# A change to a kernel

A Trainium2 kernel in raw Bass. Each change is traced through the code before it is run; then its result is given, and at the end why.

## The inputs

From the reference program:

~~~python
D_MODEL = 1024
BATCH = 1
SEQ = 256
DEPTH = 2
RMS_EPS = 1e-6
D_FF = 2816
SSD_WIDTH = D_MODEL
SSD_HEADDIM = 64
SSD_HEADS = SSD_WIDTH // SSD_HEADDIM
SSD_GROUPS = 2
SSD_HPG = SSD_HEADS // SSD_GROUPS
SSD_STATE = 128
SSD_CONV = 5
SSD_CHUNK = 128
SSD_XBC = SSD_WIDTH + 2 * SSD_GROUPS * SSD_STATE
MLA_HEADS = 8
MLA_Q_LORA = D_MODEL // 4
MLA_KV_LORA = D_MODEL // 8
MLA_NOPE = 64
MLA_ROPE = 32
MLA_QK = MLA_NOPE + MLA_ROPE
MLA_V = 64
MLA_WIDTH = MLA_HEADS * MLA_V
ROPE_BASE = 10000.0
ATTN_BLOCK = 128
CONV_WIDTH = D_MODEL // 2
CONV_GROUPS = 8
CONV_K = 3
D_MIX = SSD_WIDTH + MLA_WIDTH + CONV_WIDTH
IN_SIZES = (SSD_WIDTH, SSD_XBC, 2 * SSD_HEADS, MLA_Q_LORA, MLA_KV_LORA, MLA_ROPE, CONV_WIDTH, CONV_WIDTH, CONV_WIDTH)
D_IN = SSD_WIDTH + SSD_XBC + 2 * SSD_HEADS + MLA_Q_LORA + MLA_KV_LORA + MLA_ROPE + 3 * CONV_WIDTH
A_HEADS = 8
A_HEAD_DIM = 64
A_V_DIM = 2 * A_HEAD_DIM
A_WIDTH = A_HEADS * A_V_DIM
B_HEADS = 8
B_QK_DIM = 64
B_V_DIM = 128
CHUNK = 64
def setup_inputs(seed=0):
    out = dict(first_inputs(seed))
    for name, value in second_inputs(seed + 1).items():
        if name != "x":
            out[name + "_2"] = value
    return out
def setup_inputs(seed=0):
    import zlib
    import numpy as np
    out = dict(_drawn_inputs(seed))
    spreads = {}
    factors = {'mla_q_head_norm': 2.903,
     'norm_g_2': 7.29,
     'q_norm_g_2': 8.0,
     'k_norm_g_2': 8.0,
     'lambda_qk_2': 4.959,
     'attn_norm_g_2': 8.0,
     'conv_b_2': 31.373,
     'igate_b_2': 64.0,
     'mlstm_norm_g_2': 8.0}
    for name, (base, spread) in spreads.items():
        noise = np.random.default_rng([zlib.crc32(name.encode()), seed]).standard_normal(out[name].shape)
        drawn = base * np.exp(spread * noise) if base else spread * noise
        out[name] = __import__('jax').numpy.asarray(drawn.astype(out[name].dtype))
    for name, factor in factors.items():
        out[name] = (out[name] * factor).astype(out[name].dtype)
    return out
~~~

## The kernel

This version passes the check below. Parts that the changes do not touch are left out, as marked.

~~~python
from contextlib import ExitStack
import concourse.bass as bass
import numpy as np
from concourse import mybir
F32 = mybir.dt.float32
F32R = mybir.dt.float32r
I32 = mybir.dt.int32
ALU = mybir.AluOpType
ACT = mybir.ActivationFunctionType
AX = mybir.AxisListType
D = 1024
S = 256
# ... lines 13 to 19 left out
ON_PE = set(("warm block flip rows cn_a cn_b qkt sc pt pv cum ex xs btk cbm state fin seg apply ift chain qkf msc mse mn "
# ... lines 21 to 38 left out
    at, out = 0, {}
# ... lines 40 to 47 left out
def constants():
    i = np.arange(128)
    le = (i[:, None] <= i[None, :]).astype(np.float32)
    ge = (i[:, None] >= i[None, :]).astype(np.float32)
    eye = np.eye(128, dtype=np.float32)
    blk = (i[:, None] // 64 == i[None, :] // 64).astype(np.float32)
    neg = np.where(i[None, :] <= i[:, None], 0.0, -1e30).astype(np.float32)
    mk = np.concatenate([np.zeros((128, 128), np.float32), neg, neg], 1)
    f32 = np.float32
    inv1 = (f32(10000.0) ** (-np.arange(16, dtype=f32) / f32(16))).astype(f32)
    inv2 = (f32(10000.0) ** (-np.arange(0, 64, 2, dtype=f32) / f32(64))).astype(f32)
    inv = np.broadcast_to(np.concatenate([inv1, inv2])[None], (128, 48))
    c = np.concatenate([eye, le, ge, le - eye, ge - eye, blk, neg, np.ones((128, 128), f32), mk, inv], 1)
    g = np.zeros((128, 128), np.float32)
# ... lines 62 to 64 left out
    fwd = np.where(i[:, None] <= i[None, :], 0.0, -1e30).astype(np.float32)
    bwd = np.where(i[:, None] >= i[None, :], 0.0, -1e30).astype(np.float32)
    pick = np.zeros((128, 2, 16), np.float32)
    for p in range(0, 128, 32):
# ... lines 69 to 74 stand in the diff
        self.sems, self.count, self.value = {}, {}, {}
        self.known = False
    def sem(self, name):
        if name not in self.sems:
# ... lines 79 to 86 left out
    def up(self, name, *keys):
        return self._step(name, 1, keys)
    def landed(self, name, *keys):
        return self._step(name, 16, keys)
    def at(self, name, key):
        if self.known:
            return self.sem(name), self.value[name, key]
        return self.sem(name), 1
# ... lines 95 to 102 left out
    def wait_ge(self, sem, value):
        if self.met.get(id(sem), 0) < value:
            self.eng.wait_ge(sem, value)
            self.met[id(sem)] = value
# ... lines 107 to 109 left out
    def then_inc(self, sem, n):
        return self
    def wait_ge(self, sem, value):
        return self
# ... lines 114 to 118 left out
    def __init__(self, key, name, l, ks, step, c0, w, kind, src, pairs=None, after=()):
        self.key, self.name, self.l, self.c0, self.w = key, name, l, c0, w
        self.kind, self.src, self.pairs, self.after = kind, src, pairs, after
        self.parts = [ks[at:at + step] for at in range(0, len(ks), step)]
        self.pair = None
        self.blocks = []
# ... lines 125 to 134 stand in the diff
    "flip_u": "P35 A60 V86", "tail": "V62", "evict_gate": "V125", "silu": "A106", "gscale": "V113", "evict_up": "V125", "hsplit": "A106 V122",
    "evict_down": "V181", "evict_sm": "A124", "evict_z": "A63", "evict_uq": "A96", "evict_ukv": "A113", "evict_xbc": "V162",
    "evict_ch": "V116", "evict_pr": "V93", "evict_yc": "V130", "evict_wout": "V98", "evict_if": "A50", "ift": "P20 V108",
    "chain0": "V22 A26", "chain1": "V168", "chain2": "V169", "chain3": "V51", "chain4": "P45 V159", "chain5": "V88",
    "chain6": "A42 V87", "chain7": "P22 A37", "lam0": "V44 A24", "lam1": "V16", "hconv": "A59 V136", "hconv_silu": "A84",
    "rope2": "V105", "hq_sq": "A94", "hq_sum": "V140 G427", "hq_rope": "V444", "hq_norm": "V110", "qkf": "P45 A54", "msc": "P98",
# ... lines 141 to 146 left out
TABLE = {
    "decay0": "exp", "decay3": "log", "ex": "exp", "sc": "exp", "seg": "exp", "cn_a": "sqrt", "conv_silu": "silu",
# ... lines 149 to 153 left out
TAKES = {name: 1 for name in ("flip_x flip_lat flip_mo flip_ys flip_hb flip_oa flip_u rows cn_a cn_b qkt sc pt cum ex xs btk "
                              "cbm state fin seg ift chain4 chain7 qkf mse mn at av").split()}
TAKES.update({"as": 2, "msc": 2})
FREES = {"seg": "A", "as": "V"}
HOP = {"P": 25, "A": 6, "V": 1, "G": 80}
LEAD = {
# ... lines 160 to 162 left out
    "mix": {
        "qk": 230, "mla_head": 360, "rope1": -50, "decay": -20, "states": 140, "segment": 30, "finish": -100, "flips": 300,
        "conv": 100, "conv2": 60, "evicted": 300, "sums": -100, "kpe": 30, "skip": -20, "heads": 250, "lat": 20, "cn": -10,
# ... lines 166 to 184 left out
class Order:
    def __init__(self, stages):
# ... lines 187 to 189 left out
        self.at = {e: 0 for e in "PAVG"}
        self.ends, self.split_ends, self.owed, self.table = {}, {j: 0 for j in range(NSPLIT)}, [], None
# ... lines 192 to 195 left out
        self.add("tbanks", (4, 5, 6, 7))
# ... lines 197 to 234 left out
        self.ends[phase] = since
# ... lines 236 to 447 left out
    def mix(self, i, l):
# ... lines 449 to 468 left out
        def decay():
            yield "evict", ("sm", i)
            for x in range(4):
                yield [("decay", i, x)]
# ... lines 473 to 480 stand in the diff
        def conv(g):
            yield "evict", ("xbc", i, g)
            for c in range(4):
                yield [("conv", i, g, c)]
            yield [("conv_silu", i, g)]
        def qk(t):
# ... lines 487 to 490 left out
            for name in ("qk_sq", "qk_sum", "qk_norm", "qk_rope"):
                yield [(name, i, t)]
        def mla_head(h):
            if h == 4:
                yield "mo_a", i, 0
# ... lines 496 to 503 left out
            yield [("pv", i, h)]
            if h == 3:
                yield [("mo_a", i, 0)]
# ... lines 507 to 513 stand in the diff
            yield [("tbanks", (0, 1, 3)), ("heads", i)]
# ... lines 515 to 521 stand in the diff
            yield [("flip", "mo", i, c, 2) for c in (8, 10)]
        def states():
            yield "heads", i
            yield "conv_silu", i, 1
            yield "conv_silu", i, 0
            for t in range(2):
                yield [("xs", i, t, c) for c in (0, 4)]
            self.go(skip())
            yield "conv_silu", i, 2
            yield [("btk", i), ("cbm", i)]
            yield [("state_x", i, 1)]
            yield [("state", i, 1, g) for g in range(2)] + [("state_x", i, 0)]
            yield [("fin", i, 0, g) for g in range(2)]
            yield [("state", i, 0, g) for g in range(2)]
            yield [("fin", i, 1, g) for g in range(2)]
            yield "mo_a", i, 1
# ... lines 538 to 543 left out
        def skip():
            yield "state_x", i, 0
            for t in range(2):
                yield [("skip", i, t)]
            for t in range(2):
                yield "fin", i, t, 1
                yield [("mid", i, t)]
        def segment(n):
            g, t, q = n // 8, n // 4 % 2, n % 4
            yield [("seg", i, n)]
            if n:
                yield "apply", i, n - 1
            if g and q == 0:
                yield "fin_y", i, t, 0
            yield [("apply", i, n)]
            if n < 14:
                self.go(segment(n + 2))
        def finish(t, g):
            yield "apply", i, 8 * g + 4 * t + 3
            yield "mid", i, t
            yield "evict", ("z", i, g)
            yield [("fin_y", i, t, g)]
            yield [("fin_var", i, t, g)]
# ... lines 567 to 729 left out
class Kernel:
    def __init__(self, nc, ctx, io, order):
        self.nc, self.ctx, self.io = nc, ctx, io
        self.sig = Signals(nc, ctx)
        self.order = order
        self.blocks, self.lins = order.blocks, order.lins
        self.w_at, at = [], 0
        for lin, kk, _, _ in self.blocks:
# ... lines 738 to 754 left out
        used, self.slot, self.before = [-NRAW] * NRAW, [], []
# ... lines 756 to 771 left out
    def turned(self, name):
        self.XT[name, SHIFT], _ = self.arena(name + "S", [128, 8, S], SHIFT, F32R, base=self.top)
        self.XT[name, 0] = self.fixed(name, [128, 8, S], F32R)
        self.top += SHIFT
    def arena(self, name, shape, at, dt=F32, base=None):
# ... lines 777 to 782 left out
    def allocate(self):
# ... lines 784 to 808 left out
        self.JUNK, _ = self.arena("JUNK", [128, 512], 4096, mybir.dt.bfloat16, base=self.xn_at)
# ... lines 810 to 814 left out
        self.EYER, self.TO, self.FROM = self.R[:, 0:128], self.R[:, 384:400], self.R[:, 400:416]
        self.CUT = self.R[:, 128:384].rearrange("p (d s) -> p d s", d=2)
        self.PS = [self.ctx.enter_context(self.nc.psum_tensor(f"bank{i}", [128, 512], F32)) for i in range(8)]
        mk = lambda n, s, a, dt=F32, base=None: self.arena(n, s, a, dt, base)
# ... lines 819 to 822 left out
        self.QTQ, _ = mk("QTQ", [96, 8, S], 0)
        self.QTK, _ = mk("QTK", [96, 8, S], 16384)
# ... lines 825 to 828 left out
        p1 = m
        self.SM, m = mk("SM", [128, 2, 448], m)
        self.MV, m = mk("MV", [128, 2, 512], m)
        p3 = m
        self.QKX, _ = mk("QKX", [128, 3104], m)
        self.QK, m = mk("QK", [128, 2, 16, 96], m)
        p2 = m
# ... lines 836 to 841 stand in the diff
        self.EX, m = mk("EX", [128, 128], m)
        self.RBC, m = mk("RBC", [128, 2, S], m)
        self.CH, m = mk("CHC", [128, 4, S], m)
        self.RS, _ = mk("RS", [128, S], m)
# ... lines 846 to 850 left out
        self.MO, x = mk("MO", [128, 2, 512], 28672)
        assert x <= 32768
        self.MOQ, x = mk("MOQ", [128, 2, 512], p2)
        self.SQ1, _ = mk("SQ1", [128, 1536], 8192)
# ... lines 855 to 861 stand in the diff
        assert x <= xc
        self.XK, x = mk("XK", [128, 2, D], xc)
        self.CB, x = mk("CB", [128, 2, 2, 128], x)
        assert x <= xc + 10240
        self.YT, _ = mk("YT", [128, 2, D], 0, base=self.xn_at)
# ... lines 867 to 870 left out
        self.IFT, _ = mk("IFT", [16, S], x)
        self.PT2, h = mk("PT2", [128, 2, 384], h)
        self.T2, _ = mk("T2", [128, 2, 2, 2, 64], h)
# ... lines 874 to 879 left out
        self.VA, _ = mk("VA", [128, 2, D], h)
        self.BX, h = mk("BX", [128, 8, 260], h)
        self.HTB, _ = mk("HTB", [128, 4096], h, F32R)
        self.BC, h = mk("BC", [128, 8, S], h)
        self.VB, h = mk("VB", [128, 2, 8, 130], h)
        self.GB, _ = mk("GB", [128, 2, D], h)
# ... lines 886 to 889 left out
        self.GA, _ = mk("GA", [128, 2, D], h)
        self.BZ, h = mk("BZ", [128, 2, D], h)
        self.SQB, _ = mk("SQB", [128, 2, D], h)
        self.E2, h = mk("E2", [128, 3, 384], h)
        self.G2, h = mk("G2", [128, 5, S], h)
        self.SQ, _ = mk("SQ", [128, 2, D], 0, base=self.xn_at)
        self.POS, _ = mk("POS", [128, 4], 6016, I32, base=self.xn_at)
        self.BLANK, _ = mk("BLANK", [128, 256], 0, base=self.xn_at)
    def col(self, name, l, i=0, n=1):
        at = COL_AT[name, l] + i
        return self.COL[:, at:at + n]
    def row(self, name, l, n):
        at = ROW_AT[name, l]
# ... lines 903 to 925 left out
    def left(self, src, i=None):
# ... lines 927 to 934 left out
        if src in ("y", "mo", "ys", "cn"):
# ... lines 936 to 971 left out
class PE:
    def __init__(self, k, e):
        self.k, self.e, self.w = k, e, Waits(e)
        self.up, self.at, self.now = k.sig.up, k.sig.at, k.sig.now
# ... lines 976 to 988 left out
    def tbanks(self, banks):
# ... lines 990 to 1002 left out
    def mm(self, out, lhs, rhs, start, stop):
        return self.e.matmul(out, lhs, rhs, start=start, stop=stop, skip_group_check=True)
# ... lines 1005 to 1011 left out
        for _ in range(n):
            m = self.mm(k.PS[3][:, 0:256], k.BLANK[:, 0:128], k.BLANK[:, 0:256], True, True)
        m.then_inc(*self.up("warm_pe", x))
    def block(self, j):
        k, w = self.k, self.w
        lin, kk, first, last = k.blocks[j]
        _, hi, lo = k.split_of(j)
# ... lines 1019 to 1073 left out
        ps = self.k.PS[lin.pair[half]]
# ... lines 1075 to 1089 left out
        b, ps = self.tbank(("flip", src, i, c0), "left", (src, i, c0))
# ... lines 1091 to 1110 left out
    def rows(self, i):
        k, w = self.k, self.w
        dst = k.rows_tile(i)
        b, ps = self.tbank(("rows", i), "rows_act", i)
        w.wait_ge(*self.at("const6", 0))
        w.wait_ge(*self.at("rows_dve", i))
        for t in range(2):
            m = self.mm(ps[:, 128 * t:128 * t + 128], k.ONE, dst[:, 1, 128 * t:128 * t + 128], t == 0, True)
        m.then_inc(*self.up("rows_pe", i))
    def cn_a(self, i):
        k, w = self.k, self.w
        b, ps = self.tbank(("cn", i), "cn_dve", (i, "var"))
        w.wait_ge(*self.at("const4", 0))
        w.wait_ge(*self.at("cn_act", (i, "sq")))
        for c in range(4):
            m = self.mm(ps[32 * c:32 * c + 32, 0:256], k.BLK64[:, 0:128:4], k.CH[:, c, :], True, True)
        m.then_inc(*self.up("cn_pe", (i, "var")))
    def cn_b(self, i, c):
        k, w = self.k, self.w
        b, ps = self.tbank(("cn", i, c), "cn_dve", (i, c))
        w.wait_ge(*self.at("cn_dve", (i, "rstd")))
        self.mm(ps[:, 0:256], k.SPREAD[32 * c:32 * c + 32, :], k.RS[32 * c:32 * c + 32, :], True, True).then_inc(
# ... lines 1133 to 1135 left out
        b, ps = self.tbank(("qkt", i, g), "qkt_act", (i, g))
# ... lines 1137 to 1143 left out
    def sc(self, i, h):
        k, w = self.k, self.w
        b, ps = self.tbank(("sc", i, h), "sc_act", (i, h))
        w.wait_ge(*self.at("qkt_act", (i, 14)))
        for t in range(2):
            m = self.mm(ps[:, 256 * t:256 * t + 256], k.QTQ[:, h, 128 * t:128 * t + 128], k.QTK[:, h, :], t == 0, t == 1)
        m.then_inc(*self.up("sc_pe", (i, h)))
    def pt(self, i, h):
        k, w = self.k, self.w
        b, ps = self.tbank(("pt", i, h), "pt_act", (i, h))
# ... lines 1154 to 1158 left out
    def pv(self, i, h):
# ... lines 1160 to 1164 left out
        for t in range(2):
            at = 256 * t + 64 * (h % 4)
            for kt in range(2):
                m = self.mm(k.PS[2][:, at:at + 64], k.MPT[:, h % 2, kt, 128 * t:128 * t + 128],
                            k.MV[:, kt, 64 * h:64 * h + 64], h % 4 == 0 and t == 0 and kt == 0, kt == 1)
        m.then_inc(*self.up("pv_pe", (i, h)))
        self.emptied[2] = ("mo_dve", (i, "half", h // 4))
# ... lines 1172 to 1179 stand in the diff
                o = ps[:, 256 * t + 128 * d:256 * t + 128 * d + 128]
                self.mm(o, k.DA[:, t, d, :], (k.LE, k.GE)[d], t == 0 and d == 0, False)
# ... lines 1182 to 1189 stand in the diff
                self.mm(ps[:, at:at + 16], (k.LE, k.GE)[d], k.DA[:, t, d, 0:16], t == 0 and d == 0, True)
                m = self.mm(ps[:, at + 16:at + 32], (k.GT, k.LT)[d], k.DA[:, t, d, 0:16], False, True)
        m.then_inc(*self.up("ex_pe", i))
    def xs(self, i, t, c):
        k, w = self.k, self.w
        b, ps = self.tbank(("xs", i, t, c), "xs_act", (i, t, c))
# ... lines 1196 to 1201 left out
        b, ps = self.tbank(("btk", i), "btk_act", i)
# ... lines 1203 to 1207 left out
    def cbm(self, i):
        k, w = self.k, self.w
        b, ps = self.tbank(("cbm", i), "cbm_act", i)
        w.wait_ge(*self.at("conv_act", (i, 2)))
        for t in range(2):
            for g in range(2):
                ts = slice(128 * t, 128 * t + 128)
                m = self.mm(ps[:, 256 * t + 128 * g:256 * t + 128 * g + 128], k.XC[:, 8 + g, ts], k.XC[:, 10 + g, ts],
                            t == 0 and g == 0, True)
        m.then_inc(*self.up("cbm_pe", i))
    def state(self, i, d, g):
        k, w = self.k, self.w
        b, ps = self.tbank(("state", i, d, g), "state_act", (i, d, g))
        w.wait_ge(*self.at("btk_act", i))
        w.wait_ge(*self.at("xdd_dve", (i, d)))
        self.mm(ps[:, :], k.BTK[:, d, 128 * g:128 * g + 128], k.XDD[:, 512 * g:512 * g + 512], True, True).then_inc(
            *self.up("state_pe", (i, d, g)))
    def fin(self, i, t, g):
        k, w = self.k, self.w
        b, ps = self.tbank(("fin", i, t, g), "fin_dve", (i, t, g, 0))
        w.wait_ge(*self.at("state_act", (i, 1 - t, g)))
        self.mm(ps[:, :], k.XC[:, 10 + g, 128 * t:128 * t + 128], k.STT[:, g, :], True, True).then_inc(
            *self.up("fin_pe", (i, t, g)))
    def seg(self, i, n):
        k, w = self.k, self.w
        g, t, q = n // 8, n // 4 % 2, n % 4
# ... lines 1234 to 1248 stand in the diff
        g, t, q = n // 8, n // 4 % 2, n % 4
        w.wait_ge(*self.at("et_dve", (i, n)))
        w.wait_ge(*self.at("xs_act", (i, 1, 4)))
        if q == 0:
            self.bank_free(t)
        for x in range(2):
            h = 8 * g + 2 * q + x
            m = self.mm(k.PS[t][:, 64 * (h % 8):64 * (h % 8) + 64], k.ET[:, n % 4, 128 * x:128 * x + 128],
# ... lines 1257 to 1261 left out
        b, ps = self.tbank(("ift", i), "if_dve", (i, "out"))
# ... lines 1263 to 1283 left out
        src = (k.QH, k.AZ)[j]
        b, ps = self.tbank(("qkf", i, j, c), "qkf_act", (i, j, c))
# ... lines 1286 to 1291 left out
    def msc(self, i, p):
        k, w = self.k, self.w
        ps = [self.tbank(("msc", i, 2 * p + x), "ms_dve", (i, 2 * p + x))[1] for x in range(2)]
        for x in range(2):
            w.wait_ge(*self.at("hconv_act", (i, x)))
        for st, (at, t0, wd) in enumerate(((0, 0, 256), (256, 128, 128))):
            for x in range(2):
                rows = slice(64 * x, 64 * x + 64)
                m = self.mm(ps[x][:, at:at + wd], k.BC[rows, 4 + p, 128 * st:128 * st + 128], k.BC[rows, p, t0:t0 + wd],
# ... lines 1301 to 1303 left out
    def mse(self, i, h):
        k, w = self.k, self.w
        b, ps = self.tbank(("mse", i, h), "ms_act", (i, h))
        w.wait_ge(*self.at("chain_dve", (i, "lb")))
        w.wait_ge(*self.at("chain_act", (i, 6)))
        w.wait_ge(*self.at("const5", 0))
        self.mm(ps[:, :].rearrange("p (a s) -> p a s", a=2)[:, :, 0:128], k.EYER, k.CUT[:, 0:1, :].to_broadcast([128, 2, 128]), True, False)
        to, frm = k.TO[:, h:h + 1], k.FROM[:, h:h + 1]
# ... lines 1312 to 1314 left out
        self.mm(ps[:, 256:384], k.LB[:, 128:256], frm.to_broadcast([128, 128]), False, True).then_inc(*self.up("mse_pe", (i, h)))
    def mn(self, i, h):
        k, w = self.k, self.w
        b, ps = self.tbank(("mn", i, h), "mn_act", (i, h))
# ... lines 1319 to 1329 left out
        ps = [self.tbank(("as", i, h, r), "as_dve", (i, h, r))[1] for r in range(2)]
# ... lines 1331 to 1340 left out
        b, ps = self.tbank(("at", i, h), "at_act", (i, h))
# ... lines 1342 to 1347 left out
        b, ps = self.tbank(("av", i, h), "av_act", (i, h))
# ... lines 1349 to 1355 left out
class Scalar:
    def __init__(self, k, e):
        self.k, self.e, self.w = k, e, Waits(e)
        self.up, self.at, self.now = k.sig.up, k.sig.at, k.sig.now
# ... lines 1360 to 1373 left out
    def act(self, out, in_, func, **k):
        return self.e.activation(out, in_, func, **k)
    def setup(self):
        k = self.k
        self.e.dma_start(k.EYE, k.io["CST"][:, 0:128]).then_inc(*k.sig.landed("const0", 0))
        self.e.dma_start(k.COL[:, :], k.io["COLP"]).then_inc(*k.sig.landed("const1", 0))
# ... lines 1380 to 1384 left out
    def split(self, j):
# ... lines 1386 to 1388 left out
        raw, hi, _ = k.split_of(j)
        if j == 0:
            w.wait_ge(*self.at("raw_first", 0))
            self.act(hi[:, 0:512], raw[:, 0:512], ACT.Copy).then_inc(*self.up("hi_first", 0))
            w.wait_ge(*self.at("raw0", 0))
            self.act(hi[:, 512:1024], raw[:, 512:1024], ACT.Copy).then_inc(*self.up("hi", 0))
# ... lines 1395 to 1398 left out
        self.act(hi, raw, ACT.Copy).then_inc(*self.up("hi", j))
    def flip(self, src, i, c0, n):
        k, w = self.k, self.w
        ps = k.PS[k.bank["flip", src, i, c0]]
        hi, _ = k.left("y" if src in ("mo", "ys") else src, i)
# ... lines 1404 to 1410 left out
    def rows(self, i):
# ... lines 1412 to 1414 left out
        self.act(dst[:, 0, :], k.PS[k.bank["rows", i]][:, 0:256], ACT.Copy).then_inc(*self.up("rows_act", i))
# ... lines 1416 to 1441 left out
    def hsplit(self, i, j):
        k, w = self.k, self.w
        hi, _ = k.left("h")
        for h in range(2 if j < 5 else 1):
            c = 4 * j + 2 * h
            w.wait_ge(*self.at("dve_out", (("up", i, j), h if j < 5 else 1)))
            self.act(hi[:, c:c + 2, :].rearrange("p c s -> p (c s)"), k.H[:, j % 2, h, :], ACT.Copy).then_inc(
                *self.up("left_hi", ("h", i, c)))
    def evict(self, key):
# ... lines 1451 to 1456 left out
        if name == "if":
            w.wait_ge(*self.at("block", lin.blocks[-1]))
            self.act(k.IFT[:, :], k.PS[lin.pair[0]][0:16, 0:256], ACT.Copy).then_inc(*self.up("act_out", (key, 0), (key, 1)))
# ... lines 1460 to 1500 left out
    def conv(self, i, g, c):
# ... lines 1502 to 1506 left out
    def conv2(self, i, c):
        k, w, l = self.k, self.w, self.k.layer(i)
        w.wait_ge(*self.at("dve_out", (("pr", i), c // 2)))
        self.act(k.CW[:, c, :], k.PR[:, c, 0:256], ACT.Copy, scale=k.col("conv_w", l, c)).then_inc(*self.up("conv_tap", (i, c)))
    def conv_silu(self, i, g):
# ... lines 1512 to 1515 left out
    def decay(self, i, x):
        k, w, l = self.k, self.w, self.k.layer(i)
        if x == 0:
            w.wait_ge(*self.at("decay_dve", (i, 0)))
            self.act(k.SPT[:, 1, 0:64], k.SPT[:, 0, 0:64], ACT.Exp, scale=-1.0).then_inc(*self.up("decay_act", (i, 0)))
            self.act(k.SPT[:, 5, 0:32], k.row("ssd_a_log", l, 32), ACT.Exp).then_inc(*self.up("decay_act", (i, 1)))
        elif x == 3:
            w.wait_ge(*self.at("decay_dve", (i, "ln")))
# ... lines 1524 to 1533 left out
    def lat_y(self, i, t):
# ... lines 1535 to 1537 left out
        self.act(k.MP[:, t, 0, :], k.SM[:, t, 32:288], ACT.Copy, scale=s1)
        w.wait_ge(*self.at("rsqrt_pool", ("latk", i, t)))
        self.act(k.MP[:, t, 1, 0:128], k.SM[:, t, 288:416], ACT.Copy, scale=s2).then_inc(*self.up("lat_act", (i, t, "y")))
# ... lines 1541 to 1549 left out
    def cn_split(self, i, c):
        k, w = self.k, self.w
        hi, _ = k.left("y")
        w.wait_ge(*self.at("cn_dve", (i, c)))
        self.act(hi[:, 12 + c, :], k.CW[:, c, :], ACT.Copy, scale=k.col("conv_out_norm", k.layer(i), c)).then_inc(
            *self.up("cn_act", (i, "hi", c)))
    def qk_sq(self, i, t):
# ... lines 1557 to 1559 left out
        w.wait_ge(*self.at("kpe_pool", (i, t)))
        self.act(k.squares(t), k.QK[:, t, :, :].rearrange("p a b -> p (a b)"), ACT.Square).then_inc(*self.up("qk_act", (i, t)))
    def qkt(self, i, g):
# ... lines 1563 to 1567 left out
        self.act(o, k.PS[k.bank["qkt", i, g]][0:96, :], ACT.Copy, scale=scale).then_inc(*self.up("qkt_act", (i, g)))
# ... lines 1569 to 1578 left out
    def pt(self, i, h):
# ... lines 1580 to 1583 left out
        self.act(k.MPT[:, h % 2, :, :].rearrange("p a s -> p (a s)"), k.PS[k.bank["pt", i, h]][:, :], ACT.Copy).then_inc(*self.up("pt_act", (i, h)))
# ... lines 1585 to 1588 left out
    def cum(self, i):
        k, w = self.k, self.w
        ps = k.PS[k.bank["cum", i]]
        w.wait_ge(*self.at("cum_pe", i))
# ... lines 1593 to 1599 stand in the diff
        self.act(k.EX[:, :], k.PS[k.bank["ex", i]][:, 0:128], ACT.Exp).then_inc(*self.up("ex_act", i))
    def xs(self, i, t, c):
        k, w = self.k, self.w
        w.wait_ge(*self.at("xs_pe", (i, t, c)))
        self.act(k.XS[:, t, 128 * c:128 * c + 512], k.PS[k.bank["xs", i, t, c]][:, :], ACT.Copy).then_inc(
            *self.up("xs_act", (i, t, c)))
    def btk(self, i):
        k, w = self.k, self.w
        w.wait_ge(*self.at("btk_pe", i))
        self.act(k.BTK[:, :, :].rearrange("p t n -> p (t n)"), k.PS[k.bank["btk", i]][:, :], ACT.Copy).then_inc(
            *self.up("btk_act", i))
    def cbm(self, i):
        k, w = self.k, self.w
        w.wait_ge(*self.at("cbm_pe", i))
        self.act(k.CB[:, :, :, :].rearrange("p t g s -> p (t g s)"), k.PS[k.bank["cbm", i]][:, :], ACT.Copy).then_inc(
            *self.up("cbm_act", i))
    def state(self, i, d, g):
# ... lines 1617 to 1620 left out
        self.act(k.STT[:, g, :], k.PS[k.bank["state", i, d, g]][:, :], ACT.Copy).then_inc(*self.up("state_act", (i, d, g)))
    def seg(self, i, n):
# ... lines 1623 to 1628 left out
        self.act(k.ET[:, n % 4, :], k.PS[k.bank["seg", i, n]][:, :], ACT.Exp).then_inc(*self.up("et_act", (i, n)))
    def fin_y(self, i, t, g):
        k, w = self.k, self.w
        xs, st = k.XS[:, t, 512 * g:512 * g + 512], k.stat(("fin", i, t, g), 1)
        w.wait_ge(*self.at("fin_dve", (i, t, g, 2)))
        self.act(k.YT[:, t, 512 * g:512 * g + 512], xs, ACT.Square, accum_out=st).then_inc(*self.up("fin_act", (i, t, g)))
    def fin_norm(self, i, t, g):
        k, w = self.k, self.w
        xs, st = k.XS[:, t, 512 * g:512 * g + 512], k.stat(("fin", i, t, g), 1)
        w.wait_ge(*self.at("rsqrt_pool", ("fin", i, t, g)))
        self.act(xs, xs, ACT.Copy, scale=st).then_inc(*self.up("fin_act", (i, t, g, "y")))
# ... lines 1640 to 1649 left out
    def chain(self, i, x):
# ... lines 1651 to 1654 left out
        elif x == 6:
            w.wait_ge(*self.at("chain_dve", (i, "mt")))
            self.act(k.LB[:, :], k.G2[:, 3, :], ACT.Copy).then_inc(*self.up("chain_act", (i, 6)))
# ... lines 1658 to 1675 left out
    def qkf(self, i, j, c):
        k, w = self.k, self.w
        w.wait_ge(*self.at("qkf_pe", (i, j, c)))
        self.act(k.QT2[:, 8 * j + c:8 * j + c + 2, :].rearrange("p a s -> p (a s)"), k.PS[k.bank["qkf", i, j, c]][:, :],
                 ACT.Copy).then_inc(*self.up("qkf_act", (i, j, c)))
# ... lines 1681 to 1686 left out
    def mn(self, i, h):
        k, w = self.k, self.w
        w.wait_ge(*self.at("mn_pe", (i, h)))
        self.act(k.HB[:, :, h, 0:129], k.PS[k.bank["mn", i, h]][:, 0:260].rearrange("p (t x) -> p t x", t=2)[:, :, 0:129],
                 ACT.Copy).then_inc(*self.up("mn_act", (i, h)))
# ... lines 1692 to 1710 left out
    def at_(self, i, h):
# ... lines 1712 to 1715 left out
        self.act(k.PT2[:, h % 2, :], k.PS[k.bank["at", i, h]][:, 0:384], ACT.Copy).then_inc(*self.up("at_act", (i, h)))
    def av(self, i, h):
# ... lines 1718 to 1720 left out
        self.act(k.QH[:, :, 128 * h:128 * h + 128], k.PS[k.bank["av", i, h]][:, 0:256].rearrange("p (t x) -> p t x", t=2), ACT.Copy).then_inc(
# ... lines 1722 to 1729 left out
class Vector:
    def __init__(self, k, e):
        self.k, self.e, self.w = k, e, Waits(e)
        self.up, self.at, self.now = k.sig.up, k.sig.at, k.sig.now
# ... lines 1734 to 1762 left out
    def split(self, j):
# ... lines 1764 to 1767 left out
        if j == 0:
            w.wait_ge(*self.at("hi_first", 0))
            self.e.tensor_tensor(lo[:, 0:512], raw[:, 0:512], hi[:, 0:512].bitcast(F32), ALU.subtract).then_inc(*self.up("lo_first", 0))
            w.wait_ge(*self.at("hi", 0))
            self.e.tensor_tensor(lo[:, 512:1024], raw[:, 512:1024], hi[:, 512:1024].bitcast(F32), ALU.subtract).then_inc(*self.up("lo", 0))
            return
        w.wait_ge(*self.at("hi", j))
        self.e.tensor_tensor(lo, raw, hi.bitcast(F32), ALU.subtract).then_inc(*self.up("lo", j))
    def flip(self, src, i, c0, n):
        k, w, e = self.k, self.w, self.e
        ps = k.PS[k.bank["flip", src, i, c0]]
# ... lines 1779 to 1931 left out
    def hsplit(self, i, j):
# ... lines 1933 to 1935 left out
        for h in range(2 if j < 5 else 1):
            c = 4 * j + 2 * h
            w.wait_ge(*self.at("left_hi", ("h", i, c)))
            e.tensor_tensor(flat(lo[:, c:c + 2, :]), k.H[:, j % 2, h, :], flat(hi[:, c:c + 2, :]).bitcast(F32),
                            ALU.subtract).then_inc(*self.up("left", ("h", i, c), ("h", i, c + 1)))
    def conv(self, i, g, c):
        k, w, e, l = self.k, self.w, self.e, self.k.layer(i)
        ch, src = 4 * g + c, k.XBG[:, g % 2, c, :]
# ... lines 1944 to 1984 left out
    def decay(self, i, x):
        k, w, e, l = self.k, self.w, self.e, self.k.layer(i)
        if x == 0:
            for t in range(2):
                w.wait_ge(*self.at("act_out", (("sm", i), t)))
            e.tensor_tensor(k.SPT[:, 6, :].rearrange("p (t n) -> p t n", t=2), k.SM[:, :, 0:32],
                            k.row("ssd_dt_bias", l, 32).unsqueeze(1).to_broadcast([128, 2, 32]), ALU.add).then_inc(*self.up("decay_dve"))
            w.wait_ge(*self.now("decay_dve"))
# ... lines 1993 to 1998 left out
        else:
            w.wait_ge(*self.now("decay_dve"))
# ... lines 2001 to 2004 left out
            m.then_inc(*self.up("decay_dve", (i, "ln")))
            for d in range(2):
                a = k.SPT[:, 5, 16 * d:16 * d + 16].unsqueeze(1).to_broadcast([128, 2, 16])
                e.tensor_tensor(k.DA[:, :, d, 64:80], k.DT[:, :, 16 * d:16 * d + 16], a, ALU.mult).then_inc(*self.up("decay_dve"))
            w.wait_ge(*self.now("decay_dve"))
# ... lines 2010 to 2012 left out
            m.then_inc(*self.up("decay_dve", (i, 3)))
# ... lines 2014 to 2034 left out
    def cn_split(self, i, c):
# ... lines 2036 to 2039 left out
        e.scalar_tensor_tensor(lo[:, 12 + c, :], k.CW[:, c, :], k.col("conv_out_norm", k.layer(i), c),
                               hi[:, 12 + c, :].bitcast(F32), ALU.mult, ALU.subtract).then_inc(*self.up("left", ("cn", i, 12 + c)))
# ... lines 2042 to 2052 left out
    def qk_sum(self, i, t):
# ... lines 2054 to 2059 left out
    def qk_norm(self, i, t):
# ... lines 2061 to 2063 left out
        e.tensor_tensor(k.QK[:, t, 8:16, :], k.QK[:, t, 8:16, :], st[:, 8:16].unsqueeze(2).to_broadcast([128, 8, 96]),
# ... lines 2065 to 2068 left out
    def rope1(self, i):
# ... lines 2070 to 2073 left out
        for j, name in enumerate(("mla_q_head_norm", "mla_k_head_norm")):
            g = k.row(name, l, 96)
            for a, (x, at) in enumerate(((cos, 64), (sin, 80), (sin, 64), (cos, 80))):
                m = e.tensor_tensor(k.T1[:, a, :, j, :], x, g[:, at:at + 16].unsqueeze(1).to_broadcast([128, 2, 16]), ALU.mult)
        m.then_inc(*self.up("rope1_dve", i))
    def qk_rope(self, i, t):
        k, w, e = self.k, self.w, self.e
        x1, x2 = (k.QK[:, t, :, at:at + 16].rearrange("p (j h) x -> p j h x", j=2) for at in (64, 80))
        c1, s2, s1, c2 = (k.T1[:, a, t, :, :].unsqueeze(2).to_broadcast([128, 2, 8, 16]) for a in range(4))
# ... lines 2083 to 2090 left out
        e.tensor_tensor(x1, a, b, ALU.subtract)
        e.tensor_tensor(x2, c, d, ALU.add).then_inc(*self.up("qk_dve", (i, t)))
    def sc(self, i, h):
        k, w, e = self.k, self.w, self.e
        mx = k.stat(("scm", i, h), 2)
        w.wait_ge(*self.at("sc_pe", (i, h)))
# ... lines 2097 to 2100 left out
    def mo_a(self, i, half):
# ... lines 2102 to 2107 left out
        e.tensor_tensor(k.MO[:, :, 256 * half:256 * half + 256].rearrange("p t (h x) -> p t h x", h=4),
                        k.PS[2][:, :].rearrange("p (t h x) -> p t h x", t=2, h=4),
                        sums.unsqueeze(3).to_broadcast([128, 2, 4, 64]), ALU.mult).then_inc(*self.up("mo_dve", (i, "half", half)))
# ... lines 2111 to 2117 left out
    def mo_y(self, i, t):
        k, w, e = self.k, self.w, self.e
        o = k.MO[:, t, :].rearrange("p (h x) -> p h x", h=8)
        w.wait_ge(*self.at("rsqrt_pool", ("mo", i, t)))
        e.tensor_tensor(o, o, k.stat(("mo", i, t), 8).unsqueeze(2).to_broadcast([128, 8, 64]), ALU.mult).then_inc(
            *self.up("mo_dve", (i, t)))
    def cum(self, i):
# ... lines 2125 to 2132 stand in the diff
        step = k.SPT[:, 1, 16 * d:16 * d + 16]
        for c in (0, 4):
            w.wait_ge(*self.at("xs_act", (i, d, c)))
# ... lines 2136 to 2140 left out
        e.tensor_tensor(k.XDD[:, :].rearrange("p (h x) -> p h x", h=16), k.XS[:, d, :].rearrange("p (h x) -> p h x", h=16),
                        step.unsqueeze(2).to_broadcast([128, 16, 64]), ALU.mult).then_inc(*self.up("xdd_dve", (i, d)))
    def fin(self, i, t, g):
        k, w, e = self.k, self.w, self.e
        at = 64 * t + 32 * (1 - t)
        w.wait_ge(*self.at("fin_pe", (i, t, g)))
        e.tensor_tensor(k.YT[:, t, 512 * g:512 * g + 512].rearrange("p (h x) -> p h x", h=8),
                        k.PS[k.bank["fin", i, t, g]][:, :].rearrange("p (h x) -> p h x", h=8),
                        k.EX[:, at + 8 * g:at + 8 * g + 8].unsqueeze(2).to_broadcast([128, 8, 64]), ALU.mult).then_inc(
            *self.up("fin_dve", (i, t, g, 0)))
    def seg(self, i, n):
# ... lines 2152 to 2159 left out
        e.tensor_tensor(e3, e3, k.CB[:, t, g, :].unsqueeze(1).to_broadcast([128, 2, 128]), ALU.mult).then_inc(
            *self.up("et_dve", (i, n)))
    def skip(self, i, t):
# ... lines 2163 to 2167 left out
        e.tensor_tensor(h16(k.XK[:, t, :]), h16(k.XS[:, t, :]),
                        k.row("ssd_d", k.layer(i), 16).unsqueeze(2).to_broadcast([128, 16, 64]), ALU.mult).then_inc(
            *self.up("skip_dve", (i, t)))
    def mid(self, i, t):
# ... lines 2172 to 2184 left out
    def fin_var(self, i, t, g):
        w, e = self.w, self.e
        st = self.k.stat(("fin", i, t, g), 1)
        w.wait_ge(*self.at("fin_act", (i, t, g)))
        e.tensor_scalar(st, st, 1.0 / 512, EPS, ALU.mult, ALU.add).then_inc(*self.up("var_dve", ("fin", i, t, g)))
# ... lines 2190 to 2214 left out
    def chain(self, i, x):
        k, w, e = self.k, self.w, self.e
        SP, IF, G2 = k.SP2, k.IF, k.G2
        up, now = self.up, self.now
# ... lines 2219 to 2231 left out
        elif x == 4:
# ... lines 2233 to 2237 left out
            e.tensor_tensor(G2[:, 3, :], ps[:, 0:256], G2[:, 2, :], ALU.subtract).then_inc(*up("chain_dve", (i, "g3")))
# ... lines 2239 to 2244 left out
        elif x == 6:
            w.wait_ge(*self.at("chain_act", (i, 6)))
            e.tensor_tensor(k.LB[32:64, :], G2[32:64, 3, :], k.LB[32:64, :].bitcast(F32), ALU.subtract)
            e.tensor_tensor(k.LB[96:128, :], G2[96:128, 3, :], k.LB[96:128, :].bitcast(F32), ALU.subtract).then_inc(
                *up("chain_dve", (i, "lb")))
    def lam(self, i, x):
# ... lines 2251 to 2260 left out
        else:
            w.wait_ge(*self.at("lam_act", i))
            e.tensor_tensor(lam[:, 2:3], lam[:, 1:2], lam[:, 0:1], ALU.subtract).then_inc(*self.up("lam_dve"))
# ... lines 2264 to 2323 left out
        up, now = self.up, self.now
# ... lines 2325 to 2338 left out
    def hb_norm(self, i, t):
# ... lines 2340 to 2342 left out
        e.tensor_tensor(hh, hh, k.stat(("hbn", i, t), 8).unsqueeze(2).to_broadcast([128, 8, 128]), ALU.mult).then_inc(
# ... lines 2344 to 2358 left out
    def as_(self, i, h):
# ... lines 2360 to 2362 left out
        w.wait_ge(*self.at("const6", 0))
# ... lines 2364 to 2405 left out
    def oan_y(self, i, g):
        k, w, e, l = self.k, self.w, self.e, self.k.layer(i)
        lam_init = 0.8 - 0.6 * float(np.exp(-0.3 * l))
# ... lines 2409 to 2412 left out
        e.tensor_tensor(o4, o4, st.unsqueeze(3).to_broadcast([128, 2, 4, 128]), ALU.mult).then_inc(*self.up("oan_dve"))
# ... lines 2414 to 2418 left out
class Pool:
    def __init__(self, k, e):
        self.k, self.e, self.w = k, e, Waits(e)
        self.up, self.at, self.now = k.sig.up, k.sig.at, k.sig.now
    def program(self):
# ... lines 2424 to 2430 stand in the diff
            if name in do:
                do[name](*a)
    def setup(self):
        k = self.k
# ... lines 2435 to 2437 left out
        self.e.dma_start(k.POS[:, :], k.io["POSITIONS"]).then_inc(*k.sig.landed("const3", 0))
        self.e.dma_start(k.C[:, 128:NCONST], k.io["CST"][:, 128:NCONST]).then_inc(*k.sig.landed("const6", 0))
        self.e.dma_start(k.ROW[:, :], k.io["ROWP"]).then_inc(*k.sig.landed("const2", 0))
        self.e.dma_start(k.SPREAD[:, :], k.io["CSTG"]).then_inc(*k.sig.landed("const4", 0))
        self.e.dma_start(k.R[:, :], k.io["CSTR"]).then_inc(*k.sig.landed("const5", 0))
# ... lines 2443 to 2466 left out
    def kpe(self, i):
        k, w = self.k, self.w
        for t in range(2):
            w.wait_ge(*self.at("act_out", (("sm", i), t)))
            w.wait_ge(*self.at("lat_act", (i, t)))
            self.e.tensor_copy(k.QK[:, t, 8:16, 64:96], k.SM[:, t, 416:448].unsqueeze(1).to_broadcast([128, 8, 32])).then_inc(
                *self.up("kpe_pool", (i, t)))
    def qk_sum(self, i, t):
        k, w = self.k, self.w
        st = k.stat(("qk", i, t), 16)
# ... lines 2477 to 2482 stand in the diff
        self.rsqrt(("fin", i, t, g), 1)
    def hyb_load(self, i):
        k, w, e = self.k, self.w, self.e
        w.wait_ge(*self.at("block", k.last_block(k.order.tails[i - 1], i - 1, 1)))
# ... lines 2487 to 2496 left out
class Sync:
    def __init__(self, k, e):
        self.k, self.e, self.w = k, e, Waits(e)
        self.up, self.at, self.now = k.sig.up, k.sig.at, k.sig.now
    def program(self):
        k, w, e = self.k, self.w, self.e
        for n in range(2):
            for t in range(2):
                e.dma_start(k.X[:, t, 512 * n:512 * n + 512], k.io["x"][0, 128 * t:128 * t + 128, 512 * n:512 * n + 512]).then_inc(
                    *k.sig.landed(f"x_in{n}{t}", 0))
            if n == 0:
                first, second = (k.io["WALL"][128 * BLK * j:128 * BLK * (j + 1)].rearrange("(p n) -> p n", p=128) for j in range(2))
                e.dma_start(k.RAW0[:, 0:512], first[:, 0:512]).then_inc(*k.sig.landed("raw_first", 0))
                e.dma_start(k.RAW0[:, 512:1024], first[:, 512:1024]).then_inc(*k.sig.landed("raw0", 0))
                e.dma_start(k.RAW[:, 0, :], second).then_inc(*k.sig.landed("raw1", 1))
        for j, (lin, kk, _, _) in enumerate(k.blocks):
# ... lines 2513 to 2517 left out
            e.dma_start(k.split_of(j)[0], k.io["WALL"][at:at + 128 * size].rearrange("(p n) -> p n", p=128)).then_inc(
                *k.sig.landed(f"raw{k.slot[j]}", j))
        for n in range(2):
            for t in range(2):
                w.wait_ge(*k.x_added(LAST, n, t))
                e.dma_start(k.io["out"][0, 128 * t:128 * t + 128, 512 * n:512 * n + 512], k.X[:, t, 512 * n:512 * n + 512]).then_inc(
                    *k.sig.landed(f"out{n}{t}", 0))
# ... lines 2525 to 2527 left out
def dram(nc, arrays):
    io = {n: nc.dram_tensor(f"in_{n}_dram", a.shape, mybir.dt.from_np(a.dtype), kind="ExternalInput").ap()
          for n, a in arrays.items()}
    io["out"] = nc.dram_tensor("out_0_dram", (1, S, D), F32, kind="ExternalOutput").ap()
    return io
def build_program(nc, io, order):
    with ExitStack() as ctx:
        k = Kernel(nc, ctx, io, order)
        for engine in (PE, Scalar, Vector, Pool, Sync):
            engine(k, Dry()).program()
        k.sig.restart()
# ... lines 2539 to 2544 left out
def pack_small(inputs):
    cols = []
    for name, n in COLS:
        for l in range(L):
            a = inputs[name][l].reshape(-1)
            cols.append(np.pad(a, (0, 128 * n - a.size)).reshape(n, 128).T)
    rows = []
    for name, n in ROWS:
        for l in range(L):
            rows.append(np.broadcast_to(inputs[name][l].reshape(1, n), (128, n)))
# ... lines 2555 to 2561 stand in the diff
    parts = []
    for lin, kk, _, _ in blocks:
        k0, nk = kk[0], len(kk)
        if isinstance(lin.name, tuple):
            a = np.concatenate([inputs[n][lin.l][128 * k0:128 * (k0 + nk), lin.c0:lin.c0 + lin.w // 2] for n in lin.name], 1)
# ... lines 2567 to 2570 left out
        parts.append(a.reshape(nk, 128, lin.w).transpose(1, 0, 2).reshape(-1))
    return np.concatenate(parts)
def kernel(**inputs):
# ... lines 2574 to 2576 left out
    inputs = {k: np.asarray(v) for k, v in inputs.items()}
# ... lines 2578 to 2580 left out
    io = dram(nc, arrays)
    build_program(nc, io, order)
    r = run_bass_kernel_spmd(nc, [{f"in_{n}_dram": a for n, a in arrays.items()}], core_ids=[0])
    return r.results[0]["out_0_dram"]
~~~

## The check

Each version is built for the chip and then run in the instruction-level simulator with its race detector on. The run must end, and the outputs must be finite and agree with the reference within bounds. A version can fail by a data race, a semaphore race, a deadlock, NaN or inf, wrong values, a read of memory that it has not written, or a refusal by the build. The simulator fills memory that was never written with NaN and refuses most reads of bytes that still belong to an earlier tile.

## Change 1, to the kernel above

~~~diff
--- before.py
+++ after.py
@@ -69,6 +69,22 @@
         pick[p + np.arange(16), p // 64, np.arange(16)] = 1
     r = np.concatenate([eye, fwd, bwd, pick.reshape(128, 32)], 1)
     return np.ascontiguousarray(c, np.float32), g, r
+def scan_constants():
+    ends = [(1, 2)] + [(2 * j, 2 * j + 2) for j in range(1, 63)] + [(126, 127)]
+    i = np.arange(128)
+    runs = np.stack([(i >= a) & (i <= b) for a, b in ends]).astype(np.float32)
+    s = np.zeros((2, 128, 16, 128), np.float32)
+    for x in range(2):
+        for p in (64 * x, 64 * x + 32):
+            s[x, p + i[:16], i[:16]] = 1
+        s[x, 64 * (1 - x):64 * (1 - x) + 64] = runs[:, None, :]
+    cut = np.zeros((128, 2, 2, 128), np.float32)
+    for k, (a, b) in enumerate(ends):
+        cut[64 + k, :, 0] = np.where(i < a, -1e30, 0.0)
+        cut[64 + k, :, 1] = np.where(i > b, -1e30, 0.0)
+        cut[k, :, 0] = np.where(i > b, -1e30, 0.0)
+        cut[k, :, 1] = np.where(i < a, -1e30, 0.0)
+    return np.ascontiguousarray(np.concatenate([s[0].reshape(128, 2048), s[1].reshape(128, 2048), cut.reshape(128, 512)], 1))
 class Signals:
     def __init__(self, nc, ctx):
         self.nc, self.ctx = nc, ctx
@@ -125,10 +141,10 @@
 WORK = {
     "xsq": "A160", "rstd": "V45 G193", "rows_x": "V61", "rows": "P14 A80", "lat_sq": "A99", "lat_var": "V24 G121",
     "lat_y": "A86", "kpe": "G106", "decay0": "V48 A44", "decay1": "V115", "decay2": "V183", "decay3": "V115 A49",
-    "cum": "P198 A60 V140", "ex": "P281 A27", "conv": "A59 V205", "conv_silu": "A94", "qk_sq": "A158", "qk_sum": "V175 G94",
+    "cum": "P198 A105 V140", "ex": "P281 A27", "conv": "A59 V205", "conv_silu": "A94", "qk_sq": "A158", "qk_sum": "V175 G94",
     "qk_norm": "V116", "rope1": "V52", "qk_rope": "V225", "qkt": "P45 A75", "sc": "P88 V90 A112", "pt": "P36 A60", "pv": "P90",
     "mo_a": "V81", "mo_sq": "A63", "mo_var": "V88 G167", "mo_y": "V75", "xs": "P45 A34", "btk": "P49 A60", "cbm": "P112 A60",
-    "state_x": "V175", "state": "P95 A60", "fin": "P95 V69", "skip": "V127", "mid": "V97", "seg": "P53 A61 V90", "apply": "P36",
+    "state_x": "V175", "state": "P95 A60", "fin": "P95 V69", "skip": "V127", "mid": "V97", "seg": "P32 A61 V90", "apply": "P36",
     "fin_y": "V118 A64", "fin_var": "V16 G140", "fin_norm": "A90", "conv2": "A56 V70", "cn_sq": "A105",
     "cn_a": "P66 V50 A45 V240", "cn_b": "P43 V36", "cn_split": "A39 V48", "flip_x": "P44 A94 V86", "flip_lat": "P44 A131 V96",
     "flip_mo": "P44 A94 V96", "flip_ys": "P44 A94 V120", "flip_hb": "P44 A94 V96", "flip_oa": "P35 A182 V96",
@@ -473,8 +489,8 @@
             yield "kpe", i
             for t in range(2):
                 yield "lat_y", i, t
+            yield [("ex", i)]
             yield [("cum", i)]
-            yield [("ex", i)]
         def rope1():
             yield "rstd", i
             yield [("rope1", i)]
@@ -507,7 +523,7 @@
         def heads():
             for t in range(2):
                 yield "qk_rope", i, t
-            yield "ex", i
+            yield "cum", i
             yield "evict", ("xbc", i, 1)
             yield [("qkt", i, g) for g in range(0, 8, 2)]
             yield [("qkt", i, g) for g in range(8, 16, 2)]
@@ -515,7 +531,7 @@
             for h in range(2):
                 self.go(mla_head(h))
             yield "pv", i, 7
-            yield [("mo_a", i, 1), ("tbanks", (2, 3))]
+            yield [("mo_a", i, 1), ("scan_load", i), ("tbanks", (2, 3))]
             yield [("mo_sq", i, t) for t in range(2)]
             yield [("mo_var", i, t) for t in range(2)]
             yield [("mo_y", i, t) for t in range(2)]
@@ -836,6 +852,7 @@
         self.MP, m = mk("MP", [128, 2, 2, 256], m)
         self.LN, _ = mk("LN", [128, 2, 2, 128], m)
         self.MPT, m = mk("MPT", [128, 2, 2, 256], m)
+        self.LBF, _ = mk("LBF", [128, 512], m, F32R)
         self.DA, m = mk("DA", [128, 2, 2, 128], m)
         self.DT, m = mk("DT", [128, 2, 32], m)
         self.SPT, m = mk("SPT", [128, 7, 64], m)
@@ -855,7 +872,9 @@
         self.XS, x = mk("XS", [128, 2, D], p3)
         self.BTK, x = mk("BTK", [128, 2, 256], x)
         assert x <= p2
-        self.LBH, x = mk("LBH", [128, 512], p1, F32R)
+        self.LBT, x = mk("LBT", [128, 512], p1, F32R)
+        self.TOX, _ = mk("TOX", [128, 16, 128], 0, F32R)
+        self.FROMX, _ = mk("FROMX", [128, 16, 128], 16384, F32R)
         self.ET, _ = mk("ET", [128, 4, 512], 32768)
         self.STT, x = mk("STT", [128, 2, 512], 32768)
         self.XDD, x = mk("XDD", [128, D], x)
@@ -1172,8 +1191,6 @@
     def cum(self, i):
         k, w = self.k, self.w
         b, ps = self.tbank(("cum", i), "cum_dve", i)
-        w.wait_ge(*self.at("const6", 0))
-        w.wait_ge(*self.at("decay_dve", (i, 3)))
         w.wait_ge(*self.at("decay_act", (i, "ln")))
         for t in range(2):
             for d in range(2):
@@ -1182,8 +1199,10 @@
                 m = self.mm(o, k.LN[:, t, d, :], k.EYE, False, True)
         m.then_inc(*self.up("cum_pe", i))
     def ex(self, i):
-        k = self.k
+        k, w = self.k, self.w
         b, ps = self.tbank(("ex", i), "ex_act", i)
+        w.wait_ge(*self.at("const6", 0))
+        w.wait_ge(*self.at("decay_dve", (i, 3)))
         for t in range(2):
             for d in range(2):
                 at = 64 * t + 32 * d
@@ -1234,15 +1253,13 @@
         b, bank = self.tbank(("seg", i, n), "et_act", (i, n))
         ps = bank[:, :].rearrange("p (d x s) -> p d x s", d=2, x=2)
         w.wait_ge(*self.at("cum_dve", i))
-        w.wait_ge(*self.at("const5", 0))
-        self.mm(ps, k.EYER, k.CUT.unsqueeze(2).to_broadcast([128, 2, 2, 128]), True, False)
+        w.wait_ge(*self.at("scan_in", i))
         h0 = 8 * g + 2 * q
         for x in range(2):
-            self.mm(ps[:, :, x, :], k.TO[:, h0 + x:h0 + x + 1].to_broadcast([128, 128]),
-                    k.LBH[:, 256 * t:256 * t + 256].rearrange("p (d s) -> p d s", d=2), False, False)
+            self.mm(ps[:, :, x, :], k.TOX[:, h0 + x, :], k.LBT[:, 256 * t:256 * t + 256].rearrange("p (d s) -> p d s", d=2),
+                    x == 0, False)
         for d in range(2):
-            m = self.mm(ps[:, d, :, :], k.LBH[:, 256 * t + 128 * d:256 * t + 128 * d + 128],
-                        k.FROM[:, h0:h0 + 2].unsqueeze(2).to_broadcast([128, 2, 128]), False, d == 1)
+            m = self.mm(ps[:, d, :, :], k.LBF[:, 256 * t + 128 * d:256 * t + 128 * d + 128], k.FROMX[:, h0:h0 + 2, :], False, d == 1)
         m.then_inc(*self.up("seg_pe", (i, n)))
     def apply(self, i, n):
         k, w = self.k, self.w
@@ -1593,7 +1610,8 @@
         w.wait_ge(*self.at("kpe_pool", (i, 1)))
         for t in range(2):
             w.wait_ge(*self.at("lat_act", (i, t, "y")))
-        self.act(k.LBH[:, :], ps[:, :], ACT.Copy).then_inc(*self.up("cum_act", i))
+        self.act(k.LBT[0:64, :], ps[0:64, :], ACT.Copy)
+        self.act(k.LBF[64:128, :], ps[64:128, :], ACT.Copy).then_inc(*self.up("cum_act", i))
     def ex(self, i):
         k, w = self.k, self.w
         w.wait_ge(*self.at("ex_pe", i))
@@ -2125,8 +2143,8 @@
         k, w, e = self.k, self.w, self.e
         ps = k.PS[k.bank["cum", i]]
         w.wait_ge(*self.at("cum_act", i))
-        e.tensor_tensor(k.LBH[32:64, :], ps[32:64, :], k.LBH[32:64, :].bitcast(F32), ALU.subtract)
-        e.tensor_tensor(k.LBH[96:128, :], ps[96:128, :], k.LBH[96:128, :].bitcast(F32), ALU.subtract).then_inc(*self.up("cum_dve", i))
+        e.tensor_tensor(k.LBT[32:64, :], ps[32:64, :], k.LBT[32:64, :].bitcast(F32), ALU.subtract)
+        e.tensor_tensor(k.LBF[96:128, :], ps[96:128, :], k.LBF[96:128, :].bitcast(F32), ALU.subtract).then_inc(*self.up("cum_dve", i))
     def state_x(self, i, d):
         k, w, e = self.k, self.w, self.e
         at = 64 * d + 32 * d + 16
@@ -2424,7 +2442,7 @@
         do = {
             "setup": self.setup, "setup2": self.setup2, "rstd": self.rstd, "mix_pads": self.mix_pads,
             "lat_var": self.lat_var, "kpe": self.kpe, "qk_sum": self.qk_sum, "mo_var": self.mo_var,
-            "fin_var": self.fin_var, "hyb_load": self.hyb_load,
+            "fin_var": self.fin_var, "hyb_load": self.hyb_load, "scan_load": self.scan_load,
             "hq_sum": self.hq_sum, "hb_sum": self.hb_sum, "oan_var": self.oan_var,
         }
         for name, *a in self.k.order.phases:
@@ -2477,6 +2495,17 @@
         w.wait_ge(*self.at("var_dve", ("qk", i, t)))
         for name, n in (("k", 8), ("q", 0)):
             self.e.tensor_tensor(st[:, n:n + 8], st[:, n:n + 8], k.HM[:, 0:8], ALU.pow).then_inc(*self.up("rsqrt_pool", (name, i, t)))
+    def scan_load(self, i):
+        k, w, e = self.k, self.w, self.e
+        for h in (6, 7):
+            w.wait_ge(*self.at("sc_pe", (i, h)))
+        w.wait_ge(*self.at("cum_pe", i))
+        w.wait_ge(*self.at("kpe_pool", (i, 1)))
+        src = k.io["CSTX"]
+        e.dma_start(k.TOX[:, :, :], src[:, 0:2048].rearrange("p (h s) -> p h s", h=16)).then_inc(*k.sig.landed("scan_in"))
+        e.dma_start(k.FROMX[:, :, :], src[:, 2048:4096].rearrange("p (h s) -> p h s", h=16)).then_inc(*k.sig.landed("scan_in"))
+        e.dma_start(k.LBF[0:64, :], src[0:64, 4096:4608]).then_inc(*k.sig.landed("scan_in"))
+        e.dma_start(k.LBT[64:128, :], src[64:128, 4096:4608]).then_inc(*k.sig.landed("scan_in", i))
     def mo_var(self, i, t):
         self.rsqrt(("mo", i, t), 8)
     def fin_var(self, i, t, g):
@@ -2555,7 +2584,7 @@
     c, g, r = constants()
     return {"COLP": np.ascontiguousarray(np.concatenate(cols, 1)),
             "ROWP": np.ascontiguousarray(np.concatenate(rows, 1)), "CST": c,
-            "CSTG": g, "CSTR": r,
+            "CSTG": g, "CSTR": r, "CSTX": scan_constants(),
             "x": np.asarray(inputs["x"]), "POSITIONS": np.ascontiguousarray(
                 np.concatenate([inputs[n].reshape(2, 128).T for n in ("positions", "positions_2")], 1))}
 def pack_weights(inputs, blocks):
~~~

### Trace

1. Hunks in order.
- `scan_constants` builds a 128x4608 array.
- WORK costs change for `cum` and `seg`.
- `ex` is issued before `cum`, and `heads` gates on `cum`.
- `("scan_load", i)` joins `mo_a` 1.
- `LBF` (2048 B) takes DA's offset. `LBH` becomes `LBT` at p1. `TOX` is at 0 and `FROMX` at 16384, 8192 B each.
- PE `cum` and `ex` swap two waits.
- `seg` drops the EYER/CUT matmul and uses TOX, LBT, LBF, FROMX.
- Scalar and Vector `cum` split their writes by partition half.
- Pool gets `scan_load`: four DMAs on semaphore `scan_in`. CSTX is added to the inputs.

2. Does the new mask equal CUT? CUT masks direction 0 where s < m and direction 1 where s > m, with m the output partition. The runs are (1,2), (2,4), ..., (124,126), (126,127): 1+62+1 = 64, which fills 64 rows.
Direction 0: the TOX/LBT term masks m in [a,b], s < a. The LBF/FROMX term masks m > b, s in [a,b]. Neither touches s >= m.
- m=1: run (1,2), s=0 covered.
- m=2: run (2,4) covers s<2.
- m=3: run (2,4) covers s<2, and s=2 comes from run (1,2), since 3 > 2.
- m=64: run (64,66) covers all s<64.
- m=127: run (126,127) covers s<126, and s=126 comes from (124,126).

The mask is complete.

3. Direction 1: the terms are m in [a,b], s > b, and m < a, s in [a,b].
- m=0 lies in no run, but every s>=1 lies in a run with a>=1, so the second term covers it.
- m=1: (1,2) covers s>2, and (2,4) covers s=2.
- m=64: (62,64) covers all s>64.
- m=125: (124,126) covers s=127, and (126,127) covers s=126.
- m=126: (124,126) covers 127.

Kept elements receive only 0 times a finite number. Summed masks stay below about 1.3e32 in size, so there is no infinity, and exp gives 0.

4. Do the selectors keep the old sums? `s[x, p + i[:16], i[:16]] = 1` puts ones on rows 0-15 and 32-47 of TOX and on 64-79 and 96-111 of FROMX, for head = row offset. That is TO and FROM repeated over 128 columns. `s[x, 64 * (1 - x):...]` puts the runs in rows 64-127 of TOX and 0-63 of FROMX. The cut rows agree: `cut[64 + k]` goes to LBT[64:128] and `cut[k]` to LBF[0:64]. The reshape index 256t+128d+s is the slice `seg` reads. Column ranges 0:2048, 2048:4096 and 4096:4608 fit.

5. Do the PSUM flags in `seg` survive without the full-bank first matmul? At x=0, start=True clears the bits of the whole 2 KiB bank on all four quadrants (the Trainium skill's PSUM page) and writes 256 of 512 columns. At x=1, start=False meets clear bits and overwrites its disjoint columns. The two d matmuls then add to all 512. The free sizes are 2x128 on both sides. Every column is written once, then accumulated.

6. Each row's writer before the first read: LBT[0:64] and LBF[64:128] come from Scalar `cum`; the lo rows 32:64 and 96:128 are rewritten by Vector, covered by `cum_dve`. The other halves and both tables come by DMA, covered by `scan_in`. Rows 16-31 hold evicted PSUM and meet zeros, as before. One increment follows two Scalar activations, and the ScalarE queue is strict FIFO; `lat_y` has the same shape. What stands in DA's unused columns is in left-out lines, and a finite value there is multiplied by zero.

7. LBF against DA. Readers of DA on PE are `ex` and `cum`, and `ex` now comes first. `ex` takes over `const6` and `decay_dve`, so `cum` inherits both in PE order and keeps `decay_act`. Matmuls complete in order, so `cum_pe` implies the DA reads of `ex` are done. Scalar waits `cum_pe` before writing LBF[64:128], and Pool waits it before the DMA to LBF[0:64]. In the old order this overlay would have raced with `ex`; the swap closes it.

8. LN shares bytes with MPT. Does gating `heads` on `cum` keep that order? Scalar `cum` waits `cum_pe` and precedes Scalar `pt` in its queue, so LN is read before MPT is written.

9. LBT[64:128] against SM. LBT spans SM columns 0-447 of t=0 and 64 of t=1. Decay's reads precede `cum_pe`. The kpe copies are waited through `kpe_pool`. `lat_y` is not waited directly in `scan_load`, but `sc_pe` follows the QK projections, which consume the flipped latents that `lat_y` writes. That chain orders it, though part of it lies in left-out lines.

10. TOX against QTQ (0-8192), FROMX against QTK (16384-24576). The last readers are `sc` 6 and 7, both waited on, and the writes of QTQ and QTK precede them through `qkt_act`. Later writers: where `left("y")` lies is left out. If its chunks are 1 KiB each with hi at 0 and lo at 16384, ys chunks 0-3 cover exactly heads 0-7 (8 x 512 B) and chunks 4-7 heads 8-15. A ys flip of group 0 follows `fin_y`, which follows `apply` and therefore `seg` 0-7; group 1 segments read only the upper halves. Even the mixed case is ordered.

11. Semaphore `scan_in`: four increments of 16, with the key on the last, so the value is 64 in the first mix layer and 128 in the second. Could 64 be met early? Only the full total reaches it, and the next layer's DMAs wait on that layer's `sc_pe`, after the earlier PE wait. There is no early fill.

12. Deadlock? `scan_load` waits only on PE and Pool work issued before `mo_a` 1. The visible gate for segments is `yield "mo_a", i, 1`, and `scan_load` sits in the same list. Pool phases that need `apply` come later. No cycle shows. Whether Order accepts a name with no WORK entry is in left-out lines.

13. Build legality: the DMAs are issued from Pool, where a cast to float32r is permitted. Matmul operands are F32R on both sides, and partition starts are 0, 32, 64, 96. The arena does not grow. The removed `const5` wait guarded EYER and CUT in `seg`; `mse` has its own.

14. The evidence points to a pass. The riskiest new access is the DMA into TOX and FROMX over QTQ and QTK, closed by `w.wait_ge(*self.at("sc_pe", (i, h)))`; next is LBF over DA, closed by the `cum_pe` wait after the swap. What remains is an unseen tenant of those arena bytes, which could show as a race.

Verdict before the run: it passes the check (chance of passing: 80 in 100).

### Result

The version passed the check. It also gave the right result on a Trainium2 chip.

## Why change 1 passed

A near version failed with a data race:

~~~text
RaceCondition: Single-core race (core 0)
READ(QTK_75) without proper synchronization with prior op WRITE(FROMX_104) that updates scan_in to 32, but this READ only waited on scan_in >= 0. The prior op is SDMA packets on SWDGE queue 0 (qPoolDynamic) engines 0,1,2,3,4,5,6,7,8,9,10,11,12,13,14,15 (#6 on engine 0).
Prior Instruction I-20356 :  PL DMACopy out=[dt.float32r@FROMX_104_set:[[2048, 128], [1, 2048]]] in=[dt.float32@in_CSTX_dram_set+2048:[[4608, 128], [1, 2048]]] queue=qPoolDynamic mode=Copy oob_is_err=True cce_op=AluOpType.bypass single_packet=False ant_dge_precooked=False  update:S[scan_in]+=16
[cut]
~~~

From that version to this one:

~~~diff
--- before.py
+++ after.py
@@ -2498,5 +2498,6 @@
     def scan_load(self, i):
         k, w, e = self.k, self.w, self.e
-        w.wait_ge(*self.at("sc_pe", (i, 7)))
+        for h in (6, 7):
+            w.wait_ge(*self.at("sc_pe", (i, h)))
         w.wait_ge(*self.at("cum_pe", i))
         w.wait_ge(*self.at("kpe_pool", (i, 1)))
~~~

The easiest place to break is the overlay. `self.FROMX` is placed at 16384, where `QTK` lives, and `self.TOX` at 0, over `QTQ`. Each is 16 x 128 x 4 = 8192 bytes per partition, exactly the size of the tensor beneath. The Pool DMAs may therefore start only after every `sc` matmul has read its operands.

The loop `for h in (6, 7):` with `w.wait_ge(*self.at("sc_pe", (i, h)))` ensures that. Heads run as two chains, started by `for h in range(2): self.go(mla_head(h))`, so head number need not be issue order. `at` returns the semaphore value recorded for one key; waiting on both keys waits for the later one.

The near version waited only on `(i, 7)`. Its message reports `READ(QTK_75)` unordered with `WRITE(FROMX_104)`, the Pool DMA that raises `scan_in` to 32. The message does not name the reader's instruction. The repair adds only the wait on head 6 and passes, so the reader is an `sc` matmul issued after head 7's and no later than head 6's. The deciding rule comes from the code's semaphore values: a wait covers only increments up to its value. The message confirms the gap.

In the other direction, `seg` waits on `scan_in` at its last key, the full total of four 16-steps, as the Trainium skill's DMA page requires. For `LBF` over `DA`, `ex` now precedes `cum`, and Scalar `cum` and the Pool DMA both wait on `cum_pe`.

The trace in hindsight. The forecast was right. Step 10 decided it, with "both waited on". It did not say why head 7 alone is too little; the near version's message supplies that. 

Recounted: 64 runs, 8192 bytes for each table, `scan_in` at 64 then 128, and 448 + 64 columns of `SM` under `LBT` all agree.

Step 9's chain for `lat_y`, step 10's placement of `left("y")`, step 6's unused `DA` columns and step 12's doubt about the WORK entry rested on left-out lines. The pass settles that the build accepts the phase and that the detector reported no race in this schedule. The chip result shows right values there, without proving each ordering.

To carry over. When a DMA reloads memory whose last readers come from interleaved chains, wait on the last reader of each chain: the highest index need not be issued last, and a semaphore value covers only the increments up to it.
